# A change to a kernel

A Trainium2 kernel in Tile. Each change is traced through the code before it is run; then its result is given, and at the end why.

## The inputs

From the reference program:

~~~python
D_MODEL = 1024
BATCH = 1
SEQ = 2048
DEPTH = 1
GRID_W = 64
HEAD_DIM = 64
NA_HEADS = D_MODEL // 256
NA_WIDTH = NA_HEADS * HEAD_DIM
NA_KR_MAX = 8
NA_KC = 16
MLA_HEADS = D_MODEL // 128
MLA_NOPE = 64
MLA_ROPE = 32
MLA_V = 64
MLA_Q_RANK = 384
MLA_KV_RANK = 256
MLA_WIDTH = MLA_HEADS * MLA_V
ROPE_THETA = 10000.0
Q_BLOCK = 128
CONV_WIDTH = D_MODEL // 4
CONV_K = 3
D_MIX = NA_WIDTH + MLA_WIDTH + CONV_WIDTH
D_IN = 3 * NA_WIDTH + MLA_Q_RANK + MLA_KV_RANK + MLA_ROPE + 3 * CONV_WIDTH
OUT_GROUPS = D_MIX // HEAD_DIM
D_FF = -(-8 * D_MODEL // (3 * 256)) * 256
EPS = 1e-6
kernel_name = 'hybrid_na_mla_shortconv_encoder'
_drawn_inputs = setup_inputs
def setup_inputs(seed: int = 0) -> dict:
    key = jax.random.key(seed)
    ks = jax.random.split(key, 24)
    f32 = jnp.float32
    def dense(k, shape, fan_in, mult=1.0):
        return jax.random.normal(k, shape, f32) * (mult * fan_in ** -0.5)
    def gain(k, shape):
        return 1.0 + 0.05 * jax.random.normal(k, shape, f32)
    def small(k, shape, s):
        return s * jax.random.normal(k, shape, f32)
    L = DEPTH
    return {
        'x': jax.random.normal(ks[0], (BATCH, SEQ, D_MODEL), f32),
        'c': jax.random.normal(ks[1], (BATCH, D_MODEL), f32),
        'positions': jnp.broadcast_to(jnp.arange(SEQ, dtype=jnp.int32), (BATCH, SEQ)),
        'norm1_g': gain(ks[2], (L, D_MODEL)),
        'norm2_g': gain(ks[3], (L, D_MODEL)),
        'w_ada': dense(ks[4], (L, D_MODEL, 6 * D_MODEL), D_MODEL, 0.5),
        'b_ada': small(ks[5], (L, 6 * D_MODEL), 0.02),
        'w_in': dense(ks[6], (L, D_MODEL, D_IN), D_MODEL),
        'na_q_g': gain(ks[7], (L, HEAD_DIM)),
        'na_k_g': gain(ks[8], (L, HEAD_DIM)),
        'na_rpb': small(ks[9], (L, NA_HEADS, 2 * NA_KR_MAX - 1, 2 * NA_KC - 1), 0.05),
        'mla_q_a_g': gain(ks[10], (L, MLA_Q_RANK)),
        'mla_kv_a_g': gain(ks[11], (L, MLA_KV_RANK)),
        'mla_w_uq': dense(ks[12], (L, MLA_Q_RANK, MLA_HEADS * (MLA_NOPE + MLA_ROPE)), MLA_Q_RANK),
        'mla_w_ukv': dense(ks[13], (L, MLA_KV_RANK, MLA_HEADS * (MLA_NOPE + MLA_V)), MLA_KV_RANK),
        'mla_qn_g': gain(ks[14], (L, MLA_NOPE)),
        'mla_kn_g': gain(ks[15], (L, MLA_NOPE)),
        'mla_qr_g': gain(ks[16], (L, MLA_ROPE)),
        'mla_kr_g': gain(ks[17], (L, MLA_ROPE)),
        'conv_w': dense(ks[18], (L, CONV_K, CONV_WIDTH), CONV_K),
        'conv_b': small(ks[19], (L, CONV_WIDTH), 0.02),
        'out_norm_g': gain(ks[20], (L, D_MIX)),
        'w_out': dense(ks[21], (L, D_MIX, D_MODEL), D_MIX),
        'w_gu': dense(ks[22], (L, D_MODEL, 2 * D_FF), D_MODEL),
        'w_down': dense(ks[23], (L, D_FF, D_MODEL), D_FF),
    }
def setup_inputs(seed=0):
    import zlib
    import numpy as np
    out = dict(_drawn_inputs(seed))
    spreads = {}
    factors = {'norm1_g': 3.715,
     'norm2_g': 4.034,
     'na_q_g': 8.0,
     'na_k_g': 8.0,
     'na_rpb': 8.0,
     'mla_q_a_g': 8.0,
     'mla_kv_a_g': 5.076,
     'mla_qn_g': 8.0,
     'mla_kn_g': 8.0,
     'mla_qr_g': 8.0,
     'mla_kr_g': 8.0,
     'conv_b': 64.0,
     'out_norm_g': 4.079}
    for name, (base, spread) in spreads.items():
        noise = np.random.default_rng([zlib.crc32(name.encode()), seed]).standard_normal(out[name].shape)
        drawn = base * np.exp(spread * noise) if base else spread * noise
        out[name] = __import__('jax').numpy.asarray(drawn.astype(out[name].dtype))
    for name, factor in factors.items():
        out[name] = (out[name] * factor).astype(out[name].dtype)
    return out
~~~

## The kernel

This version passes the check below. Parts that the changes do not touch are left out, as marked.

~~~python
# ... lines 1 to 5 stand in the diff
from concourse import mybir
from concourse.masks import make_identity
from concourse._compat import with_exitstack
F32 = mybir.dt.float32
F32R = mybir.dt.float32r
BF16 = mybir.dt.bfloat16
I32 = mybir.dt.int32
# ... lines 13 to 15 left out
ET = mybir.EngineType
PSUM = bass.MemoryType.PSUM
DRAM = bass.MemoryType.DRAM
P = 128
T = 2048
D = 1024
KD = D // P
CH = 512
NCH = T // CH
NTT = CH // P
HD = 64
NAH = 4
MH = 8
NOPE = 64
ROPE = 32
QKD = NOPE + ROPE
QR = 384
KVR = 256
# ... lines 34 to 41 left out
C_N1 = 56
C_N2 = 64
# ... lines 44 to 53 left out
RWIN = [(0, 11), (4, 15), (12, 15), (20, 12)]
CWIN = [(0, 24), (8, 32), (24, 32), (40, 24)]
# ... lines 56 to 66 left out
def encoder_trunk(ctx: ExitStack, tc: tile.TileContext, x, cols, pos, inv, rg, ind, sel, b_ada, w_ada, w_adat, crow, w_in,
                  nbias, w_uq, w_ukv, w_out, w_gu, w_down, out, dbg=None):
    nc = tc.nc
    v, s, g, pe = nc.vector, nc.scalar, nc.gpsimd, nc.tensor
    dma = nc.sync.dma_start
    const = ctx.enter_context(tc.tile_pool(name="const", bufs=1))
# ... lines 73 to 79 left out
    qrh, qrl = scratch([MH * ROPE, T], "qrh"), scratch([MH * ROPE, T], "qrl")
    knh, knl = scratch([MH * NOPE, T], "knh"), scratch([MH * NOPE, T], "knl")
    krh, krl = scratch([ROPE + 1, T], "krh"), scratch([ROPE, T], "krl")
# ... lines 83 to 91 left out
    ones_f = const.tile([P, P], F32, name="ones_f")
# ... lines 93 to 97 left out
    a1 = const.tile([P, KD], F32, name="a1")
    b1 = const.tile([P, KD], F32, name="b1")
    a2 = const.tile([P, KD], F32, name="a2")
    b2 = const.tile([P, KD], F32, name="b2")
    g1b = const.tile([P, D], F32, name="g1b")
    g2b = const.tile([P, D], F32, name="g2b")
    gnq = const.tile([P, 1], F32, name="gnq")
    v.tensor_scalar(gnq, colt[:, C_NQ:C_NQ + 1], HD ** -0.5, None, ALU.mult)
    cact = const.tile([P, KD], F32, name="cact")
    s.activation(cact, colt[:, C_C:C_C + KD], AF.Silu)
    def rstd(dst, ssq, n, inv_n):
        g.tensor_scalar(dst, ssq, inv_n, EPS, ALU.mult, ALU.add)
        g.tensor_tensor(out=dst, in0=dst, in1=mh[:, 0:1].broadcast_to([P, n]), op=ALU.pow)
# ... lines 111 to 128 stand in the diff
        def bank_tp():
            return banks["tp"].tile([P, CH], F32, name="tp")
        def rstd_n(dst, ssq, n, inv_n):
            t = small.tile([P, 32], F32, name="nt")
            u = small.tile([P, 32], F32, name="nu")
            v.tensor_scalar(t[:, :n], ssq, inv_n, EPS, ALU.mult, ALU.add)
            s.activation(u[:, :n], t[:, :n], AF.Sqrt)
            v.reciprocal(u[:, :n], u[:, :n])
            w = small.tile([P, 32], F32, name="nw")
            v.tensor_tensor(out=w[:, :n], in0=u[:, :n], in1=u[:, :n], op=ALU.mult)
# ... lines 139 to 145 stand in the diff
                for k in range(2):
                    ck = cact[:, k0 + k:k0 + k + 1]
                    if k0 + k == 0:
                        v.tensor_scalar(acc, wt[:, k], ck, None, ALU.mult)
                    else:
                        v.scalar_tensor_tensor(acc, wt[:, k], ck, acc, ALU.mult, ALU.add)
            return acc
        def ada_load(i, f):
            wts = []
            for e in range(2):
                wt = ada.tile([P, D], F32, name="wt")
                r0 = (2 * i + e) * D + f * P
                dma(wt, w_adat[r0:r0 + P])
                wts.append(wt)
            return wts
        def ada_cols(i, f, wts, a_, b_, gcol):
            su = small.tile([P, 2], F32, name="su")
            for e, wt in enumerate(wts):
                v.scalar_tensor_tensor(wt, wt, 1.0, cb, ALU.mult, ALU.mult, accum_out=su[:, e:e + 1])
            b0 = C_BADA + 3 * i * KD + f
            v.tensor_tensor(out=b_[:, f:f + 1], in0=su[:, 0:1], in1=colt[:, b0:b0 + 1], op=ALU.add)
            v.scalar_tensor_tensor(a_[:, f:f + 1], su[:, 1:2], 1.0, colt[:, b0 + KD:b0 + KD + 1], ALU.add, ALU.add)
            v.tensor_tensor(out=a_[:, f:f + 1], in0=a_[:, f:f + 1], in1=colt[:, gcol + f:gcol + f + 1], op=ALU.mult)
        def ada_rows(dst, c0, j):
# ... lines 170 to 178 stand in the diff
        kta = tabs.tile([P, NT, ROPE], F32, name="kta")
        ktb = tabs.tile([P, NT, ROPE], F32, name="ktb")
        def rope_tables():
            neg = tm.tile([1, T], F32, name="neg", tag="qk")
            g.memset(neg, -1.0)
            dma(krh[ROPE:ROPE + 1, :], neg)
            posi = tm.tile([P, NT], I32, name="posi", tag="cq")
            dma(posi, pos)
            posf = tm.tile([P, NT], F32, name="posf", tag="ckv")
            v.tensor_copy(posf, posi)
            invt = tm.tile([P, 16], F32, name="invt", tag="kr")
            dma(invt, inv.broadcast_to([P, 16]))
            rgt = tm.tile([P, 2 * ROPE], F32, name="rgt", tag="qrr")
            dma(rgt, rg.broadcast_to([P, 2 * ROPE]))
            ang = tm.tile([P, NT, 16], F32, name="ang", tag="qn")
            v.tensor_tensor(out=ang, in0=posf[:, :, None].broadcast_to([P, NT, 16]),
                            in1=invt[:, None, :].broadcast_to([P, NT, 16]), op=ALU.mult)
            rn = tm.tile([P, NT, 16], F32, name="rn", tag="qrp")
            v.tensor_scalar(rn, ang, 1.0 / (2.0 * math.pi), MAGIC, ALU.mult, ALU.add)
            v.tensor_scalar(rn, rn, MAGIC, None, ALU.subtract)
            c_1 = 6.28125
            rest = 2.0 * math.pi - c_1
# ... lines 201 to 218 left out
        def split_w(raw, kk, n, eng=v):
            hi = wh.tile([P, 2, CH], F32R, name="whi")
            lo = wh.tile([P, 2, CH], F32R, name="wlo")
            s.activation(hi[:, :kk, :n], raw[:, :kk, :n], AF.Copy)
            eng.tensor_tensor(out=lo[:, :kk, :n], in0=raw[:, :kk, :n], in1=hi[:, :kk, :n].bitcast(F32),
                              op=ALU.subtract)
            return hi, lo
        def load_raw(parts):
            raw = wr.tile([P, 2, CH], F32, name="raw")
# ... lines 228 to 252 stand in the diff
            for t in range(NTT):
                pe.transpose(out=tp[:w, t * P:(t + 1) * P], in_=src(t), identity=ident)
            return tp
        def split_scaled(tp, hi, lo, gcol, w=P):
            s.activation(hi, tp, AF.Copy, scale=gcol)
            v.scalar_tensor_tensor(lo, tp, gcol, hi.bitcast(F32), ALU.mult, ALU.subtract)
        def cols_of(w, c0, n):
            return lambda k0, kk: [(0, n, w[k0 * P:(k0 + kk) * P, c0:c0 + n])]
        def load_x(c):
            xt = []
            for t in range(NTT):
                xx = xp.tile([P, D], F32, name="xx")
                dma(xx, x[c * CH + t * P:c * CH + (t + 1) * P, :])
                xt.append(xx)
            return xt
        def stats_x(xt):
            ssx = small.tile([P, NTT], F32, name="ssx")
            for t in range(NTT):
                junk = junkp.tile([P, D], BF16, name="junk")
                s.activation(junk, xt[t], AF.Square, accum_out=ssx[:, t:t + 1])
            rx = small.tile([P, NTT], F32, name="rx")
            rstd_n(rx, ssx, NTT, 1.0 / D)
            return rx
        def scale_x(xt, rx, c0=0, c1=D):
            for t in range(NTT):
                v.tensor_scalar(xt[t][:, c0:c1], xt[t][:, c0:c1], rx[:, t:t + 1], None, ALU.mult)
        def flip_x(xt, f):
            return transposes(lambda t: xt[t][:, f * P:(f + 1) * P], P)
        def modulate(tp, hT, f, eng):
            th = hp.tile([P, CH], F32R, name="hh")
            tl = hp.tile([P, CH], F32R, name="hl")
            s.activation(th, tp, AF.Identity, scale=a1[:, f:f + 1], bias=b1[:, f:f + 1])
            hf = junkp.tile([P, CH], F32, name="hf", bufs=2)
# ... lines 286 to 295 stand in the diff
            for t in range(NTT):
                junk = junkp.tile([P, D], BF16, name="junk")
                v.tensor_copy(cq[:, t], ps[t][:, :QR])
                s.activation(junk[:, :QR], cq[:, t], AF.Square, accum_out=ss[:, t:t + 1])
            rs = small.tile([P, NTT], F32, name="rsq")
            rstd_n(rs, ss, NTT, 1.0 / QR)
            for t in range(NTT):
                v.tensor_scalar(cq[:, t], cq[:, t], rs[:, t:t + 1], None, ALU.mult)
# ... lines 304 to 319 stand in the diff
                junk = junkp.tile([P, D], BF16, name="junk")
                v.tensor_copy(ckv[:, t], ps[t][:, :NKV])
                s.activation(junk[:, :KVR], ckv[:, t, :KVR], AF.Square, accum_out=ss[:, t:t + 1])
                s.activation(junk[:, KVR:NKV], ckv[:, t, KVR:], AF.Square,
                             accum_out=ss[:, NTT + t:NTT + t + 1])
            rs = small.tile([P, 2 * NTT], F32, name="rsk")
            rstd_n(rs[:, :NTT], ss[:, :NTT], NTT, 1.0 / KVR)
            rstd_n(rs[:, NTT:], ss[:, NTT:], NTT, 1.0 / ROPE)
            for t in range(NTT):
                v.tensor_scalar(ckv[:, t, :KVR], ckv[:, t, :KVR], rs[:, t:t + 1], None, ALU.mult)
                v.tensor_scalar(ckv[:, t, KVR:], ckv[:, t, KVR:], rs[:, NTT + t:NTT + t + 1], None, ALU.mult)
            kr = tm.tile([P, NTT, ROPE], F32, name="kr")
            kr2 = tm.tile([P, NTT, ROPE], F32, name="kr2")
            tsl = slice(c * NTT, (c + 1) * NTT)
            krn = ckv[:, :, KVR:]
            v.tensor_tensor(out=kr, in0=krn, in1=kta[:, tsl], op=ALU.mult)
            v.tensor_tensor(out=kr2[:, :, 0:16], in0=krn[:, :, 16:32], in1=ktb[:, tsl, 0:16], op=ALU.mult)
            v.tensor_tensor(out=kr2[:, :, 16:32], in0=krn[:, :, 0:16], in1=ktb[:, tsl, 16:32], op=ALU.mult)
            v.tensor_tensor(out=kr, in0=kr, in1=kr2, op=ALU.add)
            return ckv, kr
        def t_ckv(c, a):
# ... lines 341 to 359 stand in the diff
            ss = small.tile([P, NTT, 8], F32, name="ssn")
            for t in range(NTT):
                s.activation(qk[:, t], ps[t], AF.Copy)
                sq = junkp.tile([P, CH], F32, name="sq", bufs=2)
                s.activation(sq, qk[:, t], AF.Square)
                v.reduce_sum(ss[:, t], sq.rearrange("p (h d) -> p h d", d=HD), axis=AX.X)
            rs = small.tile([P, NTT, 8], F32, name="rsn")
            rstd_n(rs.rearrange("p a b -> p (a b)"), ss.rearrange("p a b -> p (a b)"), NTT * 8, 1.0 / HD)
            for t in range(NTT):
                qv = qk[:, t].rearrange("p (h d) -> p h d", d=HD)
                (v if t < 2 else g).tensor_tensor(out=qv, in0=qv, in1=rs[:, t, :, None].broadcast_to([P, 8, HD]),
# ... lines 371 to 380 stand in the diff
                if j < 2:
                    tv = tp.rearrange("p (r a b) -> p a r b", a=4, b=16)
                    ehv = eh.rearrange("p (a r b) -> p a r b", a=4, b=16)
                    s.activation(ehv, tv, AF.Copy, scale=gnq)
                    tg = junkp.tile([P, CH], F32, name="hf", bufs=2)
                    v.tensor_scalar(tg.rearrange("p (a r b) -> p a r b", a=4, b=16), tv, gnq, None, ALU.mult)
                    g.tensor_tensor(out=el, in0=tg, in1=eh.bitcast(F32), op=ALU.subtract)
                else:
                    split_scaled(tp, eh, el, colt[:, C_NK:C_NK + 1])
# ... lines 390 to 399 stand in the diff
            for i, (c0, w) in enumerate(CWIN):
                dma(nvg[i][c * 8:(c + 1) * 8],
                    nvt[csl, :].rearrange("(r q) d -> r q d", q=GW)[:, c0:c0 + w, :])
        carry = {}
        def w_conv(j, k0):
            return [(i * P, P, w_in[k0 * P:(k0 + 2) * P, 1440 + i * 256 + j * P:1440 + i * 256 + (j + 1) * P])
                    for i in range(3)]
        def feat_major(ps, hT, k, hi, lo):
            first, last = k == 0, k == KD - 1
            th, tl = hT[k]
# ... lines 410 to 423 stand in the diff
            ut = cv.tile([P, CH + 4], F32, name="ut")
            gb = cv.tile([P, CH + 2], F32, name="gb")
            cu = cv.tile([P, 4], F32, name=f"cu{j}")
            if c == 0:
# ... lines 428 to 444 left out
            y = cv.tile([P, CH + 2], F32, name="y")
            cw = lambda i: colt[:, C_CW + 2 * i + j:C_CW + 2 * i + j + 1]
            g.tensor_scalar(y[:, :n], ut[:, 0:n], cw(0), colt[:, C_CB + j:C_CB + j + 1], ALU.mult, ALU.add)
            v.scalar_tensor_tensor(y[:, :n], ut[:, 1:n + 1], cw(1), y[:, :n], ALU.mult, ALU.add)
            v.scalar_tensor_tensor(y[:, :n], ut[:, 2:n + 2], cw(2), y[:, :n], ALU.mult, ALU.add)
            g.tensor_tensor(out=y[:, :n], in0=y[:, :n], in1=gb[:, :n], op=ALU.mult)
# ... lines 451 to 457 stand in the diff
            for t in range(NTT):
                pv = ps[t][:, :QR].rearrange("p (h d) -> p h d", d=QKD)
                s.activation(qn[:, t], pv[:, :, :NOPE], AF.Copy)
                v.tensor_copy(qrp[:, t], pv[:, :, NOPE:])
                sq = junkp.tile([P, CH], F32, name="sq", bufs=2)
                sqn = sq[:, :4 * NOPE].rearrange("p (h d) -> p h d", d=NOPE)
                sqr = sq[:, 4 * NOPE:4 * QKD].rearrange("p (h d) -> p h d", d=ROPE)
# ... lines 465 to 471 left out
            qrr = tm.tile([P, NTT, 4, ROPE], F32, name="qrr")
# ... lines 473 to 478 left out
            tsl = slice(c * NTT, (c + 1) * NTT)
            bc = lambda ap: ap[:, :, None, :].broadcast_to([P, NTT, 4, ap.shape[-1]])
            v.tensor_tensor(out=qrr, in0=qrp, in1=bc(qta[:, tsl]), op=ALU.mult)
            g.tensor_tensor(out=qr2[:, :, :, 0:16], in0=qrp[:, :, :, 16:32], in1=bc(qtb[:, tsl, 0:16]), op=ALU.mult)
            v.tensor_tensor(out=qr2[:, :, :, 16:32], in0=qrp[:, :, :, 0:16], in1=bc(qtb[:, tsl, 16:32]), op=ALU.mult)
            v.tensor_tensor(out=qrr, in0=qrr, in1=qr2, op=ALU.add)
            return qn, qrr
# ... lines 486 to 492 stand in the diff
                split_scaled(tp, eh, el, colt[:, C_QN:C_QN + 1])
# ... lines 494 to 517 stand in the diff
                split_scaled(tp, eh, el, colt[:, C_KN:C_KN + 1])
# ... lines 519 to 531 stand in the diff
                banks[name] = c0.enter_context(tc.tile_pool(name=name + "0", bufs=n, reuse_waits="tile", space=PSUM))
            with tc.manual_schedule(engines={ET.PE, ET.Activation, ET.DVE, ET.Pool, ET.SP}):
                dma(cb, crow.broadcast_to([P, D]))
# ... lines 535 to 621 stand in the diff
    with ExitStack() as c3:
        mk3 = lambda name, bufs, **kw: c3.enter_context(tc.tile_pool(name=name, bufs=bufs, reuse_waits="tile", **kw))
        mxp = mk3("mxp", 3, side="right")
        hds = [mk3("hda", 1, side="right")]
# ... lines 626 to 645 left out
        def max_step(h, qc, j, mx):
            qh, _, kh = heads[h][:3]
            t, i = j // 2, j % 2
            qs = qh[:QKD, qc * CH + t * P:qc * CH + (t + 1) * P]
            ps = pmx.tile([P, 2, CH], F32, name="ps")
# ... lines 651 to 658 left out
        with ExitStack() as c2:
            mk = lambda name, bufs, **kw: c2.enter_context(tc.tile_pool(name=name, bufs=bufs, reuse_waits="tile", **kw))
# ... lines 661 to 673 left out
            def load_keys(c):
                csl = slice(c * CH, (c + 1) * CH)
# ... lines 676 to 680 left out
            def load_rows(r):
                for h in range(NAH):
                    a = nqp.tile([P, CH], F32R, name=f"nq{h}")
                    hs, rc = slice(h * HD, (h + 1) * HD), slice(r * CH, (r + 1) * CH)
# ... lines 685 to 687 left out
            def load_unit(r, cg):
                r0, nr = RWIN[r]
                c0, wc = CWIN[cg]
# ... lines 691 to 705 left out
            def scores(r, cg, h):
                r0, nr = RWIN[r]
                c0, wc = CWIN[cg]
# ... lines 709 to 725 left out
            def kts(r, cg):
                nr, wc = RWIN[r][1], CWIN[cg][1]
                return [(i * wc, min(4, nr - i) * wc) for i in range(0, nr, 4)]
            def flip(r, cg, h, pr):
                kt = kts(r, cg)
                tp = pst.tile([P, CH], F32, name="tp")
                for j, (o, n) in enumerate(kt):
                    pe.transpose(out=tp[:n, j * P:(j + 1) * P], in_=pr[:, o:o + n], identity=ident)
                pt = nw.tile([P, 4, P], F32, name="pt")
                n0 = kt[0][1]
                nf = sum(1 for _, n in kt if n == n0)
                s.activation(pt[:n0, :nf], tp[:n0, :nf * P].rearrange("p (j q) -> p j q", q=P), AF.Copy)
                if nf < len(kt):
                    n = kt[-1][1]
                    s.activation(pt[:n, nf], tp[:n, nf * P:(nf + 1) * P], AF.Copy)
                return pt
# ... lines 742 to 780 left out
        mk = mk3
# ... lines 782 to 784 left out
        small = mk4("small3", 4)
# ... lines 786 to 808 left out
        def dw_load(w, gb, row0, n, half, k0):
            hs = slice(half * CH, (half + 1) * CH)
            kk = min(2, n - k0)
# ... lines 812 to 816 left out
        def mix_in(c, pool, bank, res, adders, per, bper):
            csl = slice(c * CH, (c + 1) * CH)
            mh_ = pool.tile([P, KD, CH], F32R, name="th")
            ml_ = pool.tile([P, KD, CH], F32R, name="tl")
# ... lines 821 to 823 left out
            lat = xnp.tile([P, NTT, CH], F32, name="xn")
# ... lines 825 to 833 left out
            raws, sqs = {}, []
            order = (0, 1, 6, 7, 2, 3, 4, 5)
            def stats():
                f, sqh, sql = sqs.pop(0)
                fs = slice(f * 16, (f + 1) * 16)
# ... lines 839 to 914 left out
        def sums(u, tl, stage):
            h, qc = u
            acc = tl["acc"]
# ... lines 918 to 939 left out
        def score(u, kp):
            h, qc = u
            qh, ql, kh, kl, _ = heads[h]
# ... lines 943 to 954 left out
        def add_sums(kp, tl):
            acc, p = tl["acc"], tl["p"]
# ... lines 957 to 966 left out
        with tc.manual_schedule(engines={ET.PE, ET.Activation, ET.DVE, ET.Pool}):
            for n in range(0, nslots + 6, 2):
# ... lines 969 to 976 left out
                        state[u] = dict(p={}, op=None, acc=acp.tile([P, 2, CH], F32, name="acc"))
# ... lines 978 to 1014 left out
                if ui == len(mla) - 3 and kp == NP - 2:
                    mT = []
                    spare = pmx.tile([P, 2, CH], F32, name="ps")
                    nbank = iter(range(2 * KD))
                    side = mix_in(0, tTa, lambda: spare[:, next(nbank) % 2], mT, (v, g), 2, 1)
# ... lines 1020 to 1026 left out
    mk = mk4
# ... lines 1028 to 1036 left out
    def dw_prep(raw, kk):
        hi = wsp.tile([P, 2, CH], F32R, name="whi")
        lo = wsp.tile([P, 2, CH], F32R, name="wlo")
# ... lines 1040 to 1046 left out
    def gate_prep(raw):
        hi = wsp.tile([P, KD, P], F32R, name="whi")
        lo = wsp.tile([P, KD, P], F32R, name="wlo")
# ... lines 1050 to 1054 left out
    stream, loaded, split = [], list(pre), []
# ... lines 1056 to 1064 left out
        for f0, n in groups:
# ... lines 1066 to 1071 left out
    taken = [0]
    def weights_next():
        i = taken[0]
        taken[0] += 1
        while len(loaded) < min(i + 3, len(stream)):
            ld, _, args = stream[len(loaded)]
            loaded.append(ld(*args))
        while len(split) < min(i + 2, len(stream)):
            j = len(split)
            split.append(stream[j][1](*loaded[j]))
        return split[i]
    def step(side, n=1):
        for _ in range(n):
            next(side, None)
    def accumulate(lhs, x1, side, n_side=1, done=None):
        n = len(lhs)
        blocks = [(half, k0) for half in range(2) for k0 in range(0, n, 2)]
        for i, (half, k0) in enumerate(blocks):
# ... lines 1090 to 1092 left out
            hi, lo = weights_next()
            if callable(x1) and i:
                x1 = x1()
            for k in range(k0, min(k0 + 2, n)):
                th, tl = lhs[k]
                first, last = k == 0, k == n - 1
                for t in range(NTT):
                    sl = slice(t * P, (t + 1) * P)
# ... lines 1101 to 1117 left out
    def norm2(x1, res):
# ... lines 1119 to 1126 left out
        hh = tTa.tile([P, KD, CH], F32R, name="th")
        hl = tTa.tile([P, KD, CH], F32R, name="tl")
        xns = []
        for hf in range(2):
            xn = xnp.tile([P, NTT, CH], F32, name="xn")
# ... lines 1132 to 1149 left out
    def gate_up(h2, side):
        for u in range(2):
            hi, lo = weights_next()
            ps = bank()
            for k in range(KD):
                th, tl = h2[k]
# ... lines 1156 to 1170 left out
    with tc.manual_schedule(engines={ET.PE, ET.SP}):
# ... lines 1172 to 1185 left out
        for c in range(NCH):
            x1 = x1s[c]
            side = none
            for f0, n in groups:
# ... lines 1190 to 1193 left out
                if f0 == GS and 2 <= c + 2 - (c > 0) < NCH:
                    side = mix(c + 2 - (c > 0))
# ... lines 1196 to 1214 left out
def _bias_tables(rpb):
    rows = T // GW
    outs = []
    for rc in range(3):
        rgi = (0, 1, 3)[rc]
        for cc in range(3):
            cgi = (0, 1, 3)[cc]
            r0, nr = RWIN[rgi]
            c0, wc = CWIN[cgi]
# ... lines 1224 to 1270 left out
def kernel(**inputs):
# ... lines 1272 to 1275 left out
    for name, a in _layout(inputs).items():
        a = np.ascontiguousarray(a)
        arrays[f"in_{name}"] = a
        args.append(nc.dram_tensor(f"in_{name}", a.shape, mybir.dt.from_np(a.dtype), kind="ExternalInput").ap())
# ... lines 1280 to 1284 left out
~~~

## The check

Each version is built for the chip and then run in the instruction-level simulator with its race detector on. The run must end, and the outputs must be finite and agree with the reference within bounds. A version can fail by a data race, a semaphore race, a deadlock, NaN or inf, wrong values, a read of memory that it has not written, or a refusal by the build. The simulator fills memory that was never written with NaN and refuses most reads of bytes that still belong to an earlier tile. Tile gives a tile its slot at its first write; tiles of one tag take their slots in the order in which the code first writes them, while other ready work may be reordered; a deadlock over slots is found when the kernel is built. The race detector takes semaphore waits and drains, with what follows from them, as order. Queue order serves between TensorE's matmuls and transposes, except in the row-tile case below; on another engine it does not order a compute instruction's write after an earlier compute instruction's read, whatever the distance. It also counts as data races, when nothing orders them, two engines on one PSUM bank and 32-partition quadrant, reads included; two matmuls from different row tiles of one tiling mode into one bank and quadrant; and two Pool instructions in which different Q7 cores both read or both write the same 16 partitions, the cores being counted from each operand's start partition. A wait on an engine's compute instruction covers its earlier compute instructions. Most reads of SBUF or PSUM bytes last written under another tensor's name are refused, padding included.

## Change 1, to the kernel above

~~~diff
--- before.py
+++ after.py
@@ -1,5 +1,7 @@
 import math
+from collections import deque
 from contextlib import ExitStack
+from functools import partial
 import numpy as np
 import concourse.bass as bass
 import concourse.tile as tile
@@ -111,18 +113,19 @@
     with ExitStack() as c1:
         mk = lambda name, bufs, **kw: c1.enter_context(tc.tile_pool(name=name, bufs=bufs, reuse_waits="tile", **kw))
         xp = mk("xp", 4)
-        hp = mk("hp", 9)
-        ada = mk("ada", 5)
+        ada = mk("ada", 4)
         adacc = mk("adacc", 1)
+        tabs = mk("tabs", 1)
+        latq = mk("latq", 3)
+        tm = mk("tm", 1)
+        small = mk("small", 4)
+        hp = mk("hp", 8)
         junkp = mk("junk", 1)
-        small = mk("small", 4)
         wr = mk("wr", 3)
         wh = mk("wh", 2)
-        lat = mk("lat", 3)
-        tm = mk("tm", 1)
+        lat = mk("lat", 2)
         ev = mk("ev", 2)
         cv = mk("cv", 1)
-        tabs = mk("tabs", 1)
         banks = {}
         def bank_mm():
             return banks["mm"].tile([P, CH], F32, name="mm")
@@ -139,7 +142,7 @@
             v.scalar_tensor_tensor(w[:, :n], w[:, :n], -0.5, t[:, :n], ALU.mult, ALU.mult)
             v.scalar_tensor_tensor(dst, w[:, :n], 1.5, u[:, :n], ALU.add, ALU.mult)
         def ada_acc(c0):
-            acc = adacc.tile([P, CH], F32, name="acc")
+            acc = adacc.tile([P, CH], F32, name="acc", bufs=2)
             for k0 in range(0, KD, 2):
                 wt = ada.tile([P, 2, CH], F32, name="wt")
                 dma(wt, w_ada[k0 * P:(k0 + 2) * P, c0:c0 + CH].rearrange("(k p) n -> p k n", p=P))
@@ -170,9 +173,11 @@
             js = slice(j * CH, (j + 1) * CH)
             dma(dst[:, js], b_ada[:, c0 + j * CH:c0 + (j + 1) * CH].broadcast_to([P, CH]))
             acc = ada_acc(c0 + j * CH)
-            ps = bank_tp()
-            pe.matmul(ps, ones_f, acc, start=True, stop=True)
-            v.tensor_tensor(out=dst[:, js], in0=dst[:, js], in1=ps, op=ALU.add)
+            def put():
+                ps = bank_tp()
+                pe.matmul(ps, ones_f, acc, start=True, stop=True)
+                v.tensor_tensor(out=dst[:, js], in0=dst[:, js], in1=ps, op=ALU.add)
+            return put
         NT = T // P
         qta = tabs.tile([P, NT, ROPE], F32, name="qta")
         qtb = tabs.tile([P, NT, ROPE], F32, name="qtb")
@@ -228,25 +233,49 @@
             for off, w, ap in parts:
                 dma(raw[:, :ap.shape[0] // P, off:off + w], ap.rearrange("(k p) n -> p k n", p=P))
             return raw
-        def load_w(parts, kk, n):
-            return split_w(load_raw(parts), kk, n)
+        stream, loaded, split, taken = [], [], [], [0]
+        def load_upto(n):
+            while len(loaded) < min(n, len(stream)):
+                loaded.append(load_raw(stream[len(loaded)][0]))
+        def split_upto(n, eng=v):
+            while len(split) < min(n, len(stream)):
+                _, kk, w = stream[len(split)]
+                split.append(split_w(loaded[len(split)], kk, w, eng))
+        def weights_next():
+            i = taken[0]
+            taken[0] += 1
+            load_upto(i + 3)
+            split_upto(i + 2)
+            return split[i]
+        side = deque()
+        def tick():
+            if side:
+                side.popleft()()
+        def later(n):
+            side.extend([lambda: None] * n)
         def tok_major(ps, hT, nk, n, k, hi, lo):
             first, last = k == 0, k == nk - 1
             th, tl = hT[k]
+            def low(t):
+                pe.matmul(ps[t][:, :n], tl[:, t * P:(t + 1) * P], hi, start=False, stop=last)
             for t in range(NTT):
                 sl = slice(t * P, (t + 1) * P)
                 pe.matmul(ps[t][:, :n], th[:, sl], hi, start=first, stop=False)
                 pe.matmul(ps[t][:, :n], th[:, sl], lo, start=False, stop=False)
-                pe.matmul(ps[t][:, :n], tl[:, sl], hi, start=False, stop=last)
-        def proj(hT, nk, n, parts, before=None):
+                if last:
+                    low(t)
+            if not last:
+                for t in range(NTT):
+                    low(t)
+        def proj(hT, nk, n, before=None):
             ps = [bank_mm() for _ in range(NTT)]
             for k0 in range(0, nk, 2):
-                if before:
-                    before(k0)
-                kk = min(2, nk - k0)
-                hi, lo = load_w(parts(k0, kk), kk, n)
-                for k in range(kk):
+                hi, lo = weights_next()
+                for k in range(min(2, nk - k0)):
+                    if before:
+                        before(k0 + k)
                     tok_major(ps, hT, nk, n, k0 + k, hi[:, k, :n], lo[:, k, :n])
+                    tick()
             return ps
         def transposes(src, w):
             tp = bank_tp()
@@ -286,10 +315,6 @@
             v.tensor_scalar(hf, tp, a1[:, f:f + 1], b1[:, f:f + 1], ALU.mult, ALU.add)
             eng.tensor_tensor(out=tl, in0=hf, in1=th.bitcast(F32), op=ALU.subtract)
             hT.append((th, tl))
-        def make_h(xt, hT, fs):
-            for f in fs:
-                modulate(flip_x(xt, f), hT, f, g if f % 2 else v)
-        w_cq = cols_of(w_in, 768, QR)
         def p_cq(c, ps):
             cq = tm.tile([P, NTT, QR], F32, name="cq")
             ss = small.tile([P, NTT], F32, name="ssq")
@@ -304,16 +329,17 @@
             return cq
         def t_cq(c, cq):
             cqT = []
-            for k in range(QR // P):
+            def flip(k):
                 tp = transposes(lambda t: cq[:, t, k * P:(k + 1) * P], P)
-                th = lat.tile([P, CH], F32R, name="cqh")
-                tl = lat.tile([P, CH], F32R, name="cql")
+                th = latq.tile([P, CH], F32R, name="cqh")
+                tl = latq.tile([P, CH], F32R, name="cql")
                 split_scaled(tp, th, tl, colt[:, C_QA + k:C_QA + k + 1])
                 cqT.append((th, tl))
+            side.extend(partial(flip, k) for k in range(QR // P))
             return cqT
         NKV = KVR + ROPE
         def p_ckv(c, hT):
-            ps = proj(hT, KD, NKV, cols_of(w_in, 1152, NKV))
+            ps = proj(hT, KD, NKV)
             ckv = tm.tile([P, NTT, NKV], F32, name="ckv")
             ss = small.tile([P, 2 * NTT], F32, name="ssk")
             for t in range(NTT):
@@ -341,19 +367,21 @@
             ckv, kr = a
             csl = slice(c * CH, (c + 1) * CH)
             ckvT = []
-            for k in range(KVR // P):
+            def flip(k):
                 tp = transposes(lambda t: ckv[:, t, k * P:(k + 1) * P], P)
-                th = lat.tile([P, CH], F32R, name="ckh", bufs=2)
-                tl = lat.tile([P, CH], F32R, name="ckl", bufs=2)
+                th = lat.tile([P, CH], F32R, name="ckh")
+                tl = lat.tile([P, CH], F32R, name="ckl")
                 split_scaled(tp, th, tl, colt[:, C_KVA + k:C_KVA + k + 1])
                 ckvT.append((th, tl))
-            tp = transposes(lambda t: kr[:, t], ROPE)
-            eh = ev.tile([P, CH], F32R, name="eh")
-            el = ev.tile([P, CH], F32R, name="el")
-            s.activation(eh[:ROPE], tp[:ROPE], AF.Copy)
-            v.tensor_tensor(out=el[:ROPE], in0=tp[:ROPE], in1=eh[:ROPE].bitcast(F32), op=ALU.subtract)
-            dma(krh[:ROPE, csl], eh[:ROPE].bitcast(F32))
-            dma(krl[:, csl], el[:ROPE].bitcast(F32))
+            def flip_r():
+                tp = transposes(lambda t: kr[:, t], ROPE)
+                eh = ev.tile([P, CH], F32R, name="eh")
+                el = ev.tile([P, CH], F32R, name="el")
+                s.activation(eh[:ROPE], tp[:ROPE], AF.Copy)
+                v.tensor_tensor(out=el[:ROPE], in0=tp[:ROPE], in1=eh[:ROPE].bitcast(F32), op=ALU.subtract)
+                dma(krh[:ROPE, csl], eh[:ROPE].bitcast(F32))
+                dma(krl[:, csl], el[:ROPE].bitcast(F32))
+            side.extend([partial(flip, 0), partial(flip, 1), flip_r])
             return ckvT
         def heads_norm(ps):
             qk = tm.tile([P, NTT, CH], F32, name="qk")
@@ -371,10 +399,10 @@
                                                   op=ALU.mult)
             return qk
         def p_nqk(c, hT):
-            return heads_norm(proj(hT, KD, CH, cols_of(w_in, 0, CH)))
+            return heads_norm(proj(hT, KD, CH))
         def t_nqk(c, qk):
             csl = slice(c * CH, (c + 1) * CH)
-            for j in range(4):
+            def flip(j):
                 tp = transposes(lambda t: qk[:, t, j * P:(j + 1) * P], P)
                 eh = ev.tile([P, CH], F32R, name="eh")
                 el = ev.tile([P, CH], F32R, name="el")
@@ -390,10 +418,11 @@
                 psl = slice((j % 2) * P, (j % 2 + 1) * P)
                 dma((nqh if j < 2 else nkhd)[psl, csl], eh.bitcast(F32))
                 dma((nql if j < 2 else nkld)[psl, csl], el.bitcast(F32))
+            side.extend(partial(flip, j) for j in range(4))
         def p_nv(c, hT):
             csl = slice(c * CH, (c + 1) * CH)
-            ps = proj(hT, KD, KVR, cols_of(w_in, 512, KVR))
-            nv = tm.tile([P, NTT, KVR], F32, name="nv", tag="ckv")
+            ps = proj(hT, KD, KVR)
+            nv = cv.tile([P, NTT, KVR], F32, name="nv")
             for t in range(NTT):
                 s.activation(nv[:, t], ps[t][:, :KVR], AF.Copy)
             dma(nvt[csl, :].rearrange("(t p) d -> p t d", p=P), nv)
@@ -410,14 +439,15 @@
             for i in range(3):
                 sl = slice(i * P, (i + 1) * P)
                 pe.matmul(ps[i], hi[:, sl], th, start=first, stop=False)
-                pe.matmul(ps[i], hi[:, sl], tl, start=False, stop=False)
-                pe.matmul(ps[i], lo[:, sl], th, start=False, stop=last)
+                pe.matmul(ps[i], lo[:, sl], th, start=False, stop=False)
+                pe.matmul(ps[i], hi[:, sl], tl, start=False, stop=last)
         def p_conv(c, hT, j):
             ps = [bank_mm() for _ in range(3)]
             for k0 in range(0, KD, 2):
-                hi, lo = load_w(w_conv(j, k0), 2, 3 * P)
+                hi, lo = weights_next()
                 for k in range(2):
                     feat_major(ps, hT, k0 + k, hi[:, k], lo[:, k])
+                    tick()
             conv(c, j, ps)
         def conv(c, j, ps):
             tok0 = c * CH
@@ -451,7 +481,7 @@
             o0 = 1 if c == 0 else 0
             dma(mixT[768 + j * P:768 + (j + 1) * P, tok0 - 1 + o0:tok0 - 1 + n], y[:, o0:n])
         def p_uq(c, cqT, grp):
-            ps = proj(cqT, QR // P, QR, cols_of(w_uq, grp * QR, QR))
+            ps = proj(cqT, QR // P, QR)
             ss = small.tile([P, 2, NTT * 4], F32, name="ssu")
             qn = tm.tile([P, NTT, 4, NOPE], F32, name="qn")
             qrp = tm.tile([P, NTT, 4, ROPE], F32, name="qrp")
@@ -486,7 +516,7 @@
         def t_uq(c, a, grp):
             qn, qrr = a
             csl = slice(c * CH, (c + 1) * CH)
-            for j in range(2):
+            def flip(j):
                 tp = transposes(lambda t: qn[:, t, 2 * j:2 * j + 2].rearrange("p h d -> p (h d)"), P)
                 eh = ev.tile([P, CH], F32R, name="eh")
                 el = ev.tile([P, CH], F32R, name="el")
@@ -494,24 +524,26 @@
                 psl = slice((grp * 2 + j) * P, (grp * 2 + j + 1) * P)
                 dma(qnh[psl, csl], eh.bitcast(F32))
                 dma(qnl[psl, csl], el.bitcast(F32))
-            tp = transposes(lambda t: qrr[:, t].rearrange("p h d -> p (h d)"), P)
-            eh = ev.tile([P, CH], F32R, name="eh")
-            el = ev.tile([P, CH], F32R, name="el")
-            s.activation(eh, tp, AF.Copy)
-            v.tensor_tensor(out=el, in0=tp, in1=eh.bitcast(F32), op=ALU.subtract)
-            psl = slice(grp * P, (grp + 1) * P)
-            dma(qrh[psl, csl], eh.bitcast(F32))
-            dma(qrl[psl, csl], el.bitcast(F32))
+            def flip_r():
+                tp = transposes(lambda t: qrr[:, t].rearrange("p h d -> p (h d)"), P)
+                eh = ev.tile([P, CH], F32R, name="eh")
+                el = ev.tile([P, CH], F32R, name="el")
+                s.activation(eh, tp, AF.Copy)
+                v.tensor_tensor(out=el, in0=tp, in1=eh.bitcast(F32), op=ALU.subtract)
+                psl = slice(grp * P, (grp + 1) * P)
+                dma(qrh[psl, csl], eh.bitcast(F32))
+                dma(qrl[psl, csl], el.bitcast(F32))
+            side.extend([partial(flip, 0), partial(flip, 1), flip_r])
         def ukv(off):
             wv = w_ukv.rearrange("a (h d) -> a h d", d=P)
             def parts(k0, kk):
                 return [(h * HD, HD, wv[k0 * P:(k0 + kk) * P, h, off:off + HD]) for h in range(MH)]
             return parts
         def p_kn(c, ckvT):
-            return heads_norm(proj(ckvT, 2, CH, ukv(0)))
+            return heads_norm(proj(ckvT, 2, CH))
         def t_kn(c, kn):
             csl = slice(c * CH, (c + 1) * CH)
-            for j in range(4):
+            def flip(j):
                 tp = transposes(lambda t: kn[:, t, j * P:(j + 1) * P], P)
                 eh = ev.tile([P, CH], F32R, name="eh")
                 el = ev.tile([P, CH], F32R, name="el")
@@ -519,13 +551,33 @@
                 psl = slice(j * P, (j + 1) * P)
                 dma(knh[psl, csl], eh.bitcast(F32))
                 dma(knl[psl, csl], el.bitcast(F32))
+            side.extend(partial(flip, j) for j in range(4))
         def p_v(c, ckvT):
-            ps = proj(ckvT, 2, CH, ukv(HD))
+            ps = proj(ckvT, 2, CH)
             for t in range(NTT):
                 vt = ev.tile([P, MH, HD], F32, name="vt")
                 s.activation(vt, ps[t].rearrange("p (h d) -> p h d", d=HD), AF.Copy)
                 dma(vd[:, :, c * NTT + t, :], vt)
-        cb = junkp.tile([P, D], F32, name="cb")
+        def queue_w(parts, nk, n):
+            for k0 in range(0, nk, 2):
+                kk = min(2, nk - k0)
+                stream.append((parts(k0, kk), kk, n))
+        w_cq = cols_of(w_in, 768, QR)
+        for k0 in range(0, KD, 2):
+            stream += [(w_cq(k0, 2), 2, QR), (w_conv(0, k0), 2, 3 * P)]
+        for c in range(NCH):
+            if c:
+                queue_w(w_cq, KD, QR)
+            queue_w(cols_of(w_in, 1152, NKV), KD, NKV)
+            queue_w(cols_of(w_in, 0, CH), KD, CH)
+            queue_w(cols_of(w_uq, 0, QR), QR // P, QR)
+            queue_w(cols_of(w_in, 512, KVR), KD, KVR)
+            queue_w(ukv(0), 2, CH)
+            queue_w(cols_of(w_uq, QR, QR), QR // P, QR)
+            for j in range(1 if c == 0 else 0, 2):
+                queue_w(lambda k0, kk, j=j: w_conv(j, k0), KD, 3 * P)
+            queue_w(ukv(HD), 2, CH)
+        cb = adacc.tile([P, D], F32, name="cb")
         hT = []
         with ExitStack() as c0:
             for name, n in (("mm", 7), ("tp", 1)):
@@ -535,87 +587,102 @@
                 xt = load_x(0)
                 s.activation(cb, cb, AF.Silu)
                 wts = {0: ada_load(0, 0)}
-                raws = {}
-                def fetch(k0):
-                    raws[k0] = load_raw(w_cq(k0, 2)), load_raw(w_conv(0, k0))
-                fetch(0)
+                load_upto(2)
                 wts[1] = ada_load(0, 1)
                 rx = stats_x(xt)
                 scale_x(xt, rx, 0, 2 * P)
                 ps_q = [bank_mm() for _ in range(NTT)]
                 ps_c = [bank_mm() for _ in range(3)]
-                wq = wc = None
                 tp = flip_x(xt, 0)
                 for f in range(KD):
                     k = f % 2
+                    load_upto(f + 3)
+                    ada_cols(0, f, wts.pop(f), a1, b1, C_N1)
                     if f + 2 < KD:
                         wts[f + 2] = ada_load(0, f + 2)
-                        if k:
-                            fetch(f + 1)
-                    ada_cols(0, f, wts.pop(f), a1, b1, C_N1)
+                    if k == 0:
+                        split_upto(f + 1)
                     modulate(tp, hT, f, g)
                     if k == 0:
-                        rq, rc = raws.pop(f)
-                        wq = split_w(rq, 2, QR)
-                        wc = split_w(rc, 2, 3 * P, g)
+                        split_upto(f + 2, g)
                     if f == 0:
                         scale_x(xt, rx, 2 * P)
+                    wq, wc = split[f - k], split[f - k + 1]
                     tok_major(ps_q, hT, KD, QR, f, wq[0][:, k, :QR], wq[1][:, k, :QR])
                     if f + 1 < KD:
                         tp = flip_x(xt, f + 1)
                     feat_major(ps_c, hT, f, wc[0][:, k], wc[1][:, k])
+                load_upto(KD + 2)
+                split_upto(KD + 1)
                 cq = p_cq(0, ps_q)
                 conv(0, 0, ps_c)
+                taken[0] = KD
         banks.update(mm=mk("pmm", 6, space=PSUM), tp=mk("ptp", 2, space=PSUM))
-        rest = [lambda f0=f0: [ada_cols(1, f, ada_load(1, f), a2, b2, C_N2) for f in (f0, f0 + 1)]
-                for f0 in range(0, KD, 2)]
-        rest += [lambda j=j: ada_rows(g1b, 2 * D, j) for j in range(2)]
-        rest += [lambda j=j: ada_rows(g2b, 5 * D, j) for j in range(2)]
+        def cols2(f0):
+            for f in (f0, f0 + 1):
+                ada_cols(1, f, ada_load(1, f), a2, b2, C_N2)
+            return lambda: None
+        rest = deque([partial(cols2, f0) for f0 in range(0, KD, 2)]
+                     + [partial(ada_rows, d, c0, j) for d, c0 in ((g1b, 2 * D), (g2b, 5 * D)) for j in range(2)])
+        def flip_h(xt, hT, ahead):
+            if len(hT) < min(KD, ahead):
+                f = len(hT)
+                modulate(flip_x(xt, f), hT, f, g if f % 2 else v)
         def vectors():
             if rest:
-                rest.pop(0)()
-        for c in range(NCH):
-            lastc = c == NCH - 1
-            if c:
-                hT = []
-                cq = p_cq(c, proj(hT, KD, QR, w_cq, lambda k0: make_h(xt, hT, range(k0, k0 + 2))))
-            else:
-                rope_tables()
-            kv = p_ckv(c, hT)
-            cqT = t_cq(c, cq)
-            qk = p_nqk(c, hT)
-            ckvT = t_ckv(c, kv)
-            if not lastc:
+                puts.append(rest.popleft()())
+        def drain():
+            while side:
+                tick()
+        puts = []
+        with tc.manual_schedule(engines={ET.PE, ET.SP}):
+            for c in range(NCH):
+                lastc = c == NCH - 1
+                if c:
+                    xt, hT = xn, hn
+                    cq = p_cq(c, proj(hT, KD, QR, lambda k: flip_h(xt, hT, k + 3)))
+                else:
+                    rope_tables()
+                drain()
+                vectors()
+                kv = p_ckv(c, hT)
+                if not lastc:
+                    xn, hn = load_x(c + 1), []
+                cqT = t_cq(c, cq)
+                later(1)
+                ckvT = t_ckv(c, kv)
+                side.extend(puts)
+                puts.clear()
+                qk = p_nqk(c, hT)
+                drain()
+                if not lastc:
+                    scale_x(xn, stats_x(xn))
+                vectors()
                 u0 = p_uq(c, cqT, 0)
+                later(3)
+                t_nqk(c, qk)
+                p_nv(c, hT)
+                drain()
+                t_uq(c, u0, 0)
+                side.extend(puts)
+                puts.clear()
+                kn = p_kn(c, ckvT)
                 if c:
                     vectors()
-                t_nqk(c, qk)
-                p_nv(c, hT)
-                t_uq(c, u0, 0)
                 u1 = p_uq(c, cqT, 1)
-                vectors()
-                xt = load_x(c + 1)
-                scale_x(xt, stats_x(xt))
+                drain()
+                later(2)
+                t_kn(c, kn)
+                t_uq(c, u1, 1)
                 if c:
                     p_conv(c, hT, 0)
-                t_uq(c, u1, 1)
-                kn = p_kn(c, ckvT)
-                vectors()
+                side.extend(puts)
+                puts.clear()
+                if not lastc:
+                    later(5 - len(side))
+                    side.extend([partial(flip_h, xn, hn, KD)] * 5)
                 p_conv(c, hT, 1)
-                t_kn(c, kn)
                 p_v(c, ckvT)
-            else:
-                p_nv(c, hT)
-                t_nqk(c, qk)
-                p_conv(c, hT, 0)
-                p_conv(c, hT, 1)
-                u0 = p_uq(c, cqT, 0)
-                kn = p_kn(c, ckvT)
-                t_uq(c, u0, 0)
-                u1 = p_uq(c, cqT, 1)
-                t_kn(c, kn)
-                p_v(c, ckvT)
-                t_uq(c, u1, 1)
     SC = QKD ** -0.5
     c4 = ctx.enter_context(ExitStack())
     mk4 = lambda name, bufs, **kw: c4.enter_context(tc.tile_pool(name=name, bufs=bufs, reuse_waits="tile", **kw))
~~~

### Trace

1. Hunks in order.
 - Imports: `deque` and `partial`.
 - Pools: `hp` 9→8, `ada` 5→4, new `latq` 3, `lat` 3→2. `tm` stays at `mk("tm", 1)`; pools are reordered.
 - `ada_acc`: `acc` gets `bufs=2`. `ada_rows` returns a deferred `put`.
 - Weights: `load_w` is replaced by `stream`/`loaded`/`split`, `weights_next`, a `side` deque and `tick`.
 - `tok_major` and `feat_major`: matmul order changes.
 - `t_*` functions: flips are queued in `side`. `nv` moves from `tm` tag `ckv` to `cv`.
 - `cb` moves to `adacc`. `queue_w` fills the stream.
 - The prologue uses the stream. The main loop moves under `manual_schedule(engines={ET.PE, ET.SP})` with a new order.

2. Space. Per partition, `hp` loses one `hh` and one `hl` (2048 each, -4096). `ada` loses 4096. `acc` adds 2048. `nv` adds 4·256·4 = 4096. `cb` keeps its 4096, and `cqh`/`cql` keep 3 slots, `ckh`/`ckl` 2. The net is -2048, so space does not grow.

3. Does the stream order match the consumers? The prologue entries alternate `w_cq(k0)` and `w_conv(0, k0)`, indices 0..7. At f=0,1 `split[f - k]` and `split[f - k + 1]` are 0 and 1; at f=2,3 they are 2 and 3; at f=7, 6 and 7. For c=0 the stream continues ckv 4, nqk 4, uq0 2, nv 4, kn 1, uq1 2, conv1 4, v 1. The loop calls `p_ckv`, `p_nqk`, `p_uq(0)`, `p_nv`, `p_kn`, `p_uq(1)`, `p_conv(1)`, `p_v`. For c≥1, cq comes first and conv0 before conv1 in both. The orders agree, and `taken[0] = KD` makes 8 the first index after the prologue.

4. Prologue slots (`wr` 3, `wh` 2, `ada` 4). f=0: `load_upto(3)` adds raw 2 to raws 0 and 1 of `load_upto(2)`, and splits 0 and 1 are made. f=1: raw 3 takes raw 0's slot, already split. f=2: raw 4 takes raw 1's; split 2 takes split 0's after the matmuls of f=1. f=4: raw 6 takes raw 3's, split at f=2. f=7: raw 9 takes raw 6's, split at f=6. After the loop, `split_upto(KD + 1)` makes split 8 in the slot of split 6, last read at f=7. `wts[f + 2]` is loaded after `ada_cols(0, f)` frees two of four slots. Program order is feasible here. On exit, loaded has 10 entries (raws 0..9) and split 9 (0..8).

5. Matmul order. In `tok_major`, bank t starts with `start=first` on th·hi, and the bank's stop is in `low(t)` when `last`. For k=0 the low terms follow all four starts, each in its own `ps[t]`. `feat_major` moves the stop to the third product. Each bank has one start and one stop, so the sums are unchanged.

6. Do the `hh` slots allow the early flips? For c=1, before conv1, the side count comes to at most 5 and `later(5 - len(side))` pads it. Ticks k=0..4 take those and k=5,6,7 flip features 0,1,2 into slots whose last readers were conv1's k=0,1,2. `p_v` ticks flip 3 and 4. For c=0, side is 2+4+3 = 9 before the flips, so only flip 0 occurs by the end of `p_v`; then `flip_h(xt, hT, 3)` at k=0 continues from length 1. `hT[k]` exists at each use.

7. Now the `tm` tags, one slot each. `p_cq(0, ps_q)` runs in the prologue: `cq = tm.tile([P, NTT, QR], F32, name="cq")`, first written by `v.tensor_copy(cq[:, t], ...)`. Its last readers are the transposes in `t_cq`'s `flip`. Between them, in code order, stands `rope_tables()` with `posi = tm.tile([P, NT], I32, name="posi", tag="cq")` and `dma(posi, pos)`. So `posi` is the second tile of a one-slot tag and its first write waits until all readers of chunk 0's `cq` finish. Was that satisfiable before? Formerly this stretch was outside any manual schedule, so the `dma` and whatever depended on it could go after `t_cq`'s transposes, while other SP loads went ahead.

8. Now the stretch has a fixed order on PE and SP. SP order for c=0: the DMAs of `rope_tables` (`krh` row, then `dma(posi, pos)`), then raws from `weights_next`. PE order: `p_ckv`'s matmuls k=0..7, then `p_nqk`'s, whose ticks run the cq flips. The `drain()` after `rope_tables()` finds `side` empty, since `t_cq` is called after `p_ckv`.

9. By hand: the first `weights_next` has i=8: `load_upto(11)` issues raw 10 on SP, after `posi`; `split_upto(10)` makes split 9 from raw 9, already loaded. PE can do k=0,1 with split 8 and k=2,3 with split 9. With i=9, `split_upto(11)` makes split 10 from raw 10. With i=10, PE needs split 10 for k=4. Raw 10's DMA stands behind `dma(posi, pos)` on SP. That DMA waits for `cq`'s slot. The slot waits for three groups of cq transposes on PE. The first stands behind all of `p_ckv` and nqk k=0, hence behind the k=4 matmul. The cycle is: posi DMA → cq transposes → ckv k=4 matmul → split 10 → raw 10 → posi DMA.

10. Can something break it? Three raws cannot help: only 0..9 are issued before `rope_tables`, by `load_upto(KD + 2)`. The engine of `dma` is `nc.sync.dma_start` for both loads, so both are on SP. `cq` cannot be released early, as `t_cq(c, cq)` reads the same tile. A separate slot is not given: `tm` has `bufs=1` and neither call passes `bufs`. The omitted lines 201 to 218 lie in the table code after this DMA and cannot remove its wait. The question closes with a real cycle.

11. Remaining tags, briefly. `neg` (tag qk) precedes the first `qk`. `posf` (tag `ckv`) precedes chunk 0's `ckv`, and `nv` no longer shares that tag. `qk` is flipped in `p_nv`'s ticks (3 idle, then 4 of 8) before `p_kn` writes the tag again. `puts` are run while their `acc` has two slots; `vectors` is called 2+3+3+3 times against 8 entries, so all gates are done. No second fault is seen there.

12. Weighing: space, stream order and matmul flags hold. The shared `cq` slot between chunk 0's `cq` and `posi` is incompatible with PE and SP both kept in program order. The cycle depends on no timing and would be met when slots are assigned, before any simulation. The forecast is a deadlock found by the build.

Verdict before the run: it deadlocks (chance of passing: 5 in 100).

### Result

The version deadlocked.

~~~text
DeadlockException: Deadlock detected!
Tile posi_663 (needed by I-664, InstDMACopy from kernel.py::191) is waiting for a slot of tag 'cq' of pool 'tm' (bufs=1); all of that tag's slots are held by cq_603.
Tile ut_3316 (needed by I-3319, InstTensorCopy from kernel.py::461) is waiting for a slot of tag 'ut' (without tag= or offset=, a tile's tag is its name) of pool 'cv' (bufs=1); all of that tag's slots are held by ut_1840.
Tile gb_3317 (needed by I-3320, InstTensorCopy from kernel.py::462) is waiting for a slot of tag 'gb' (without tag= or offset=, a tile's tag is its name) of pool 'cv' (bufs=1); all of that tag's slots are held by gb_1841.
If the tiles on a line above must be live at the same time, raise bufs= for their tag or give some of them another tag.
  line 1348, in kernel: with tile.TileContext(nc, schedule_with_timeline_sim=True) as tc:
~~~

## Trying a fix

Step 9 found it: `posi_663`, first written by I-664, waits for the one slot of `tm` tag `cq`, held by `cq_603`. The `ut_3316` and `gb_3317` lines name later `cv` tiles stalled behind it. `posi` needs a slot independent of `cq`.

~~~diff
--- before.py
+++ after.py
@@ -188,5 +188,5 @@
             g.memset(neg, -1.0)
             dma(krh[ROPE:ROPE + 1, :], neg)
-            posi = tm.tile([P, NT], I32, name="posi", tag="cq")
+            posi = tm.tile([P, NT], I32, name="posi", tag="posi")
             dma(posi, pos)
             posf = tm.tile([P, NT], F32, name="posf", tag="ckv")
~~~

With its own tag, `posi` needs nothing from the queued flips, so raw 10 can follow on SP. The new slot holds 16 int32, 64 bytes per partition before padding, against 2048 freed by the change. The deferred readers of `ckv`, `qk` and `qn` come before their slots are rewritten in code order. What remains is a fault in omitted lines or a race that the deadlock hid. Chance of passing: 83 in 100.

The patched version passed the check.

The run confirms that a slot of its own for `posi` removes the deadlock and that no second fault stood behind it in the check; the patched version was not run on a chip. That the `ut` and `gb` waits were consequences fits, since both went with it. The patch cures the fault and adds no order. It gives up only the sharing of 64 bytes per partition before padding. Calling `rope_tables()` before `p_cq(0, ps_q)` is another candidate, untested.

## Why change 1 failed

The deciding rule, that a first write needs a free slot and that a deadlock over slots is found at the build, is in the stated check; the fixed order on PE and SP comes from `tc.manual_schedule` in the code. The earlier kernel had the same shared tag and also called `t_cq` after `p_ckv`, but its chunk loop stood in no manual schedule, so ready weight loads and transposes could be placed before the blocked DMA.

On a chip. The build stops while the instructions are being ordered, so no program exists and nothing reaches a chip.

The trace in hindsight. Steps 7 and 9 decided the verdict, and they hold. Step 8's SP order leaves out the four `ada_load` DMAs of the `vectors()` call, which stand between the DMAs of `rope_tables` and the raws; they too are behind `dma(posi, pos)`, so the cycle stays. Step 10 credits `load_upto(KD + 2)` with issuing the raws, but raw 9 is issued at f=7, as step 4 says, and that call adds none; the count 0..9 is right. Step 5 is wrong in one detail without effect: in `feat_major` the stop was on the third matmul before as well, and the change only swaps the second and third products. Step 11's clearance of the tags `qk` and `ckv` agrees with the patched version, which keeps both tags and the `side` order. Step 10 set lines 201 to 218 aside soundly, since they follow the DMA. The trace did not foresee the `ut` and `gb` lines, likely consequences.

To carry over. When a change fixes the order of a DMA queue and of TensorE, look for a tile whose first write is a DMA on that queue while every slot of its tag is held by tiles that TensorE has still to read: if a load queued behind that DMA feeds matmuls ahead of those reads, the build deadlocks.
